# A change to a kernel

A Trainium2 kernel in raw Bass. Each change is traced through the code before it is run; then its result is given, and at the end why.

## The inputs

From the reference program:

~~~python
D_MODEL = 1024
BATCH = 1
SEQ = 512
DEPTH = 2
MEM_LEN = 256
D_FF = 2816
D_CONV = 512
CONV_WIDTH = 31
D_SGU = 512
SGU_GROUPS = 4
SGU_CHUNK = 128
SGU_GROUP_DIM = D_SGU // SGU_GROUPS
NSA_HEADS = 8
NSA_KV_GROUPS = 2
NSA_HEADS_PER_GROUP = NSA_HEADS // NSA_KV_GROUPS
NSA_HEAD_DIM = 64
CMP_LEN = 32
CMP_STRIDE = 16
SEL_BLOCK = 64
TOP_N = 16
WINDOW = 512
Q_BLOCK = 128
X_HEADS = 4
X_HEAD_DIM = 128
N_BRANCHES = 3
NEG_INF = -1e30
FORCE_SCORE = 1e4
EPS = 1e-6
COLS_CONV = 2 * D_CONV
COLS_SGU = 2 * D_SGU
COLS_Q = NSA_HEADS * NSA_HEAD_DIM
COLS_KV = 3 * 2 * NSA_KV_GROUPS * NSA_HEAD_DIM
COLS_NSA_GATE = NSA_HEADS * 3
COLS_MERGE = N_BRANCHES * D_MODEL
IN_COLS = COLS_CONV + COLS_SGU + COLS_Q + COLS_KV + COLS_NSA_GATE + COLS_MERGE
SPLITS = [COLS_CONV,
          COLS_CONV + COLS_SGU,
          COLS_CONV + COLS_SGU + COLS_Q,
          COLS_CONV + COLS_SGU + COLS_Q + COLS_KV,
          COLS_CONV + COLS_SGU + COLS_Q + COLS_KV + COLS_NSA_GATE]
~~~

The reference program's inputs, by name, type and shape:

~~~text
x: float32 [1, 512, 1024]
mem: float32 [1, 256, 1024]
norm_ffn1: float32 [2, 1024]
ffn1_wi: float32 [2, 1024, 5632]
ffn1_wo: float32 [2, 2816, 1024]
norm_mix: float32 [2, 1024]
w_in: float32 [2, 1024, 6424]
conv_w: float32 [2, 31, 512]
conv_b: float32 [2, 512]
conv_ln_g: float32 [2, 512]
conv_ln_b: float32 [2, 512]
conv_out: float32 [2, 512, 1024]
sgu_norm: float32 [2, 512]
sgu_ws: float32 [2, 4, 128, 128]
sgu_b: float32 [2, 4, 128]
sgu_out: float32 [2, 512, 1024]
nsa_q_norm: float32 [2, 64]
nsa_k_norm: float32 [2, 3, 64]
cmp_pe: float32 [2, 2, 32, 64]
cmp_w1: float32 [2, 2, 2048, 64]
cmp_w2: float32 [2, 2, 64, 64]
nsa_out: float32 [2, 512, 1024]
w_out: float32 [2, 1024, 1024]
norm_xattn: float32 [2, 1024]
mem_norm: float32 [2, 1024]
xq: float32 [2, 1024, 512]
xkv: float32 [2, 1024, 1024]
xq_norm: float32 [2, 128]
xk_norm: float32 [2, 128]
xo: float32 [2, 512, 1024]
norm_ffn2: float32 [2, 1024]
ffn2_wi: float32 [2, 1024, 5632]
ffn2_wo: float32 [2, 2816, 1024]
~~~

## The kernel

This version passes the check below. Parts that the changes do not touch are left out, as marked.

~~~python
from contextlib import ExitStack
import concourse.bass as bass
from concourse import mybir
F32 = mybir.dt.float32
F32R = mybir.dt.float32r
BF16 = mybir.dt.bfloat16
ALU = mybir.AluOpType
ACT = mybir.ActivationFunctionType
AX_X = mybir.AxisListType.X
P = 128
EPS = 1e-6
NEG = -1e30
def trunk(nc, x, mem, norm_ffn1, ffn1_wi, ffn1_wo, norm_mix, w_in, conv_w, conv_b, conv_ln_g,
# ... lines 14 to 16 left out
    _, T, D = x.shape
    L = norm_ffn1.shape[0]
    M = mem.shape[1]
    F = ffn1_wo.shape[1]
# ... lines 21 to 23 left out
    DH = nsa_q_norm.shape[1]
    XDH = xq_norm.shape[1]
    CMP_LEN = cmp_pe.shape[2]
# ... lines 27 to 32 left out
    KD = D // P
    KB = DC // P
    TT = T // P
# ... lines 36 to 56 left out
    U_XQ = U_WO + 8
    U_XO = U_XQ + 4
    U_F2 = U_XO + 4
    U = U_F2 + FFN
    assert U % 4 == 0
    ctx = ExitStack()
    with ctx:
        def sb(name, shape, dt=F32):
            return ctx.enter_context(nc.sbuf_tensor(name, shape, dt))
# ... lines 66 to 68 left out
        xT = sb("xT", [P, KD, T])
        gxH = sb("gxH", [P, KD, T], F32R)
        gxL = sb("gxL", [P, KD, T], F32R)
# ... lines 72 to 91 left out
        sacc = sb("sacc", [P, T])
        sq = sb("sq", [P, 2, T])
# ... lines 94 to 118 left out
        NP_ROWS = 126
        NPAR = NP_ROWS + 4 * CONV_W
        pall = sb("pall", [P, L + 1, NP_ROWS])
        cwt = sb("cwt", [P, P])
        par = sb("par", [P, NPAR])
# ... lines 124 to 134 left out
        xnat = big[:, :].rearrange("p (a d) -> p a d", a=TT)
# ... lines 136 to 150 left out
        ctab = convb[:, 0:4 * P].rearrange("p (a c) -> p a c", a=4)
        G_F1, G_MIX, G_X, G_MEM, G_F2 = 0, 8, 16, 24, 32
        P_CB, P_LG, P_LB, P_SG = 40, 44, 48, 52
        P_XQ, P_XK, P_NQ, P_NK, P_PE, P_CW = 56, 57, 58, 59, 62, NP_ROWS
        def col(c, rows=slice(0, P)):
            return par[rows, c:c + 1]
        pg = ctx.enter_context(nc.psum_tensor("pg", [P, 4, T], F32))
        pA = ctx.enter_context(nc.psum_tensor("pA", [P, 4, T], F32))
        pS, pT, pO = pA[:, 0:2, :], pA[:, 2, :], pA[:, 3, :]
# ... lines 160 to 165 left out
        def probs(s):
            w = T if s % 2 == 0 else T // 2
            at = 0 if s % 2 == 0 else 4 * T
# ... lines 169 to 217 left out
        def sig(name, per_layer, lead=0):
            rises[name] = (per_layer, lead)
            return ctx.enter_context(nc.semaphore(name))
        def risen(s, layer, n):
            per_layer, lead = rises[s.name]
            return layer * per_layer + (lead + n)
# ... lines 224 to 227 left out
        evac = sig("evac", U, 8)
        gx_h = sig("gx_h", 4 * KD)
        gx_l = sig("gx_l", 4 * KD)
        sq_done = sig("sq_done", 4 * KD)
        sq_used = sig("sq_used", 4 * KD, 2)
# ... lines 233 to 297 left out
        x_exp = sig("x_exp", 4)
        x_p = sig("x_p", 4)
        xpv = sig("xpv", 4)
        xo_h = sig("xo_h", 4)
        xo_l = sig("xo_l", 4)
        xo_mm = sig("xo_mm", 4)
        xo_ev = sig("xo_ev", 4)
        par_in = sig("par_in", 1)
        cw_tr = sig("cw_tr", 1)
# ... lines 307 to 313 stand in the diff
        fin_tr = ctx.enter_context(nc.semaphore("fin_tr"))
        fin0_tr = sig("fin0_tr", 0)
        fin0_cp = sig("fin0_cp", 0)
        fin_act = ctx.enter_context(nc.semaphore("fin_act"))
        fin_dve = ctx.enter_context(nc.semaphore("fin_dve"))
        FIN = (fin_act, fin_act, fin_dve, fin_act)
        def fin_count(n):
# ... lines 321 to 334 stand in the diff
                s = u % 2
                sp.wait_ge(split_l, risen(split_l, l, u - 1 + 4 * i))
                half = kt // 2
                for h in (1, 0):
                    sp.dma_start(raw[:, s, h * half:(h + 1) * half, :], src(h, half))\
                        .then_inc(landed[s], 16)
            def cols_of(w, c0):
                def src(h, half):
                    return k_rows(w)[:, h * half:(h + 1) * half, c0:c0 + P]
                return src
            def at_col(w, c0, width=P):
# ... lines 346 to 351 stand in the diff
                for j in range(4):
                    load_small(cwt[j * CONV_W:(j + 1) * CONV_W, :],
                               conv_w[l, :, j * P:(j + 1) * P])
                load_small(wsn[:, :, :], sgu_ws[l].rearrange("g t s -> t g s"))
                load_small(bbc[:, :, :].rearrange("p g t -> p (g t)"),
                           sgu_b[l].rearrange("g t -> (g t)").partition_broadcast(P))
                for half in range(2):
                    r = slice(half * DH, (half + 1) * DH)
                    for i in range(2):
                        rows = cmp_w1[l][i].rearrange("(j d) e -> d j e", d=DH)
                        for x in range(2):
                            load_small(w1[i][x][r, :, :], rows[:, x * HL:(x + 1) * HL, :])
                        load_small(w2[r, i, :], cmp_w2[l][i])
            def ffn(l, u, wi, wo, before_last=None):
                ft = 0
# ... lines 367 to 373 stand in the diff
                            unit(l, u + c, i, at_col(wi, c0))
                    u += 2 * n
                    rows_ = wo[ft * P:(ft + n) * P, :]
                    with sp.Fori(0, KD // 4) as i:
                        for c in range(4):
                            unit(l, u + c, i, at_col(rows_, i * (4 * P) + c * P), n)
                    u += KD
                    ft += n
            for l in range(L):
# ... lines 383 to 385 left out
                for j in range(4):
                    unit(l, U_CONV + 2 * j, 0, cols_of(win, j * P))
                    unit(l, U_CONV + 2 * j + 1, 0, cols_of(win, DC + j * P))
                for i in range(6):
                    unit(l, U_KV + i, 0, cols_of(win, C_KV + i * P))
                def pair_cols(j):
                    def src(h, half):
                        return k_rows(win)[:, :, C_Q + (j + 4 * h) * DH:C_Q + (j + 4 * h + 1) * DH]
                    return src
                def pair_loads(u, j):
                    sp.wait_ge(split_l, risen(split_l, l, u - 1))
                    for h in range(2):
                        sp.dma_start(raw[:, u % 2, :, h * DH:(h + 1) * DH],
                                     pair_cols(j)(h, 0)).then_inc(landed[u % 2], 16)
                pair_loads(U_Q0, 0)
                for j in range(4):
                    unit(l, U_SGU + j, 0, cols_of(win, C_SGU + DS + j * P))
                for j in range(4):
                    unit(l, U_SGU + 4 + j, 0, cols_of(win, C_SGU + j * P))
                pair_loads(U_Q1, 1)
                for i in range(2):
                    u = U_NG + i
                    sp.wait_ge(split_l, risen(split_l, l, u - 1))
                    for h in range(2):
                        k0 = 4 * i + 2 * h
                        sp.dma_start(raw[:, u % 2, 2 * h:2 * h + 2, :],
# ... lines 412 to 415 left out
                def gate(n):
                    c0 = C_MG + BRANCH[n // 8] * D + n % 8 * P
                    unit(l, gate_unit(n), 0, cols_of(win, c0))
                gate(0)
                gate(1)
                for n in range(24):
                    m, u = n % 8, branch_unit_of(n)
                    if n < 16:
                        unit(l, u, 0, cols_of((sgu_out, conv_out)[n // 8][l], m * P), KB)
                    else:
                        sp.wait_ge(split_l, risen(split_l, l, u - 1))
# ... lines 427 to 433 left out
                    if n == 18:
                        sp.wait_ge(st_mm, risen(st_mm, l, NSTEP))
# ... lines 436 to 448 left out
            sp.wait_ge(fin0_cp, 1)
            for hf in range(2):
                for a in range(TT):
                    cols = slice(hf * T, (hf + 1) * T)
                    if hf:
                        sp.wait_ge(FIN[a], fin_count(a))
                    sp.dma_start(out[0, a * P:(a + 1) * P, cols], xnat[:, a, cols])\
                      .then_inc(stored, 16)
            sp.wait_ge(stored, 16 * 2 * TT)
        @block.gpsimd
        def _(pool):
            pool.sem_inc(split_l, risen(split_l, 0, 0))
# ... lines 461 to 493 left out
            def low(l, s, i=0):
                n = rows_of(s)
                pool.wait_ge(split_h, risen(split_h, l, s + 1 + 4 * i))
                pool.tensor_tensor(wL[:, s % 4, 0:n, :], raw[:, s % 2, 0:n, :],
                                   wH[:, s % 4, 0:n, :].bitcast(F32), ALU.subtract)\
                                       .then_inc(split_l, 1)
# ... lines 500 to 503 left out
            for l in range(L):
                lows(l, 0, U_KV)
                k, o, term = 0, cacc[:, CT, :], wsn[:, :, :].rearrange("p g t -> p (g t)")
                for u in range(U_KV, U_XKV):
# ... lines 508 to 510 left out
                    for _ in range(0 if u < U_KV + 2 else 1 if u < U_G else 2):
# ... lines 512 to 517 left out
                        else:
# ... lines 519 to 521 left out
                            pool.tensor_tensor(o, o, term, ALU.add)
# ... lines 523 to 529 left out
        def _(pe):
            mm = pe.matmul
            def unit(l, u, i, kt, rh, rl, n=T, before=None, between=None):
                s = u % 4
                pe.wait_ge(split_l, risen(split_l, l, u + 1 + 4 * i))
                pe.wait_ge(evac, risen(evac, l, u - 3 + 4 * i))
                o = pg[:, s, 0:n]
                for k in range(kt):
                    if before:
                        before(k)
                    mm(o, wH[:, s, k, :], rh(k), start=(k == 0), stop=False)
                    if between:
                        between()
                    mm(o, wH[:, s, k, :], rl(k), start=False, stop=False)
                    if between:
                        between()
                    last = mm(o, wL[:, s, k, :], rh(k), start=False, stop=(k == kt - 1))
                    if k == kt - 1:
                        last.then_inc(unit_mm, 1)
                    if between:
                        between()
            def stat(l, s, weights, n=T):
                pe.wait_ge(stat_in, risen(stat_in, l, s + 1 if s < 6 else s))
                mm(pO[:, 0:n], weights[:, :], sacc[:, 0:n], start=True, stop=True)\
# ... lines 554 to 561 left out
            gH, gL = (lambda k: gxH[:, k, :]), (lambda k: gxL[:, k, :])
            def norm_ready(l, n):
                def before(k):
                    pe.wait_ge(gx_l, risen(gx_l, l, KD * n + k + 1))
                return before
            def ffn(l, u, f, n_norm, s_norm):
                ft = 0
                for ch, n in enumerate(CH):
                    first = 0
                    if ch == 0:
                        for c in range(4):
                            unit(l, u + c, 0, KD, gH, gL,
                                 before=norm_ready(l, n_norm) if c == 0 else None,
                                 between=within(14, lambda: stat(l, s_norm, ones))
# ... lines 576 to 581 stand in the diff
                            unit(l, u + c, i, KD, gH, gL)
                    u += 2 * n
                    def hid(k):
                        pe.wait_ge(hid_l, risen(hid_l, l, f * FT + ft + k + 1))
                    for m in range(KD):
                        unit(l, u + m, 0, n, lambda k: hH[:, k, :], lambda k: hL[:, k, :],
                             before=hid if m == 0 else None)
                        if f == 1 and l == L - 1 and ch == len(CH) - 1 and m == 5:
                            pe.wait_ge(evac, risen(evac, l, u + 4))
                            for a in range(TT):
                                for k in range(4):
                                    last = turn(pA[:, a, k * P:(k + 1) * P],
                                                xT[:, k, a * P:(a + 1) * P])
                            last.then_inc(fin0_tr, 1)
                    u += KD
                    ft += n
            def turn(dst, src, k=P):
# ... lines 599 to 616 stand in the diff
                    pe.wait_ge(t_free, risen(t_free, l, n + 1))
                    pe.wait_ge(evac, risen(evac, l, U_KV + 4 + 2 * n))
                    for a in range(TT):
                        last = turn(pT[:, a * P:(a + 1) * P], tb[:, n, a * P:(a + 1) * P])
                    last.then_inc(v_tr, 1)
                pe.wait_ge(small, risen(small, l, 16 * 18))
                turn(pA[:, 0, 0:4 * CONV_W], cwt[0:4 * CONV_W, :], 4 * CONV_W).then_inc(cw_tr, 1)
                unit(l, U_CONV, 0, KD, gH, gL, before=norm_ready(l, 1))
                unit(l, U_CONV + 1, 0, KD, gH, gL)
                unit(l, U_CONV + 2, 0, KD, gH, gL, between=within(6, lambda: stat(l, 1, ones)))
                for g in range(GROUPS):
                    last = turn(pT[:, g * P:(g + 1) * P], wsn[:, g, :])
                last.then_inc(ws_tr, 1)
                for j in range(3, 8):
                    unit(l, U_CONV + j, 0, KD, gH, gL)
                for j in range(4):
                    unit(l, U_KV + j, 0, KD, gH, gL)
                unit(l, U_KV + 4, 0, KD, gH, gL, between=within(6, lambda: stat(l, 2, bdon)))
                v_rows(0)
                unit(l, U_KV + 5, 0, KD, gH, gL)
# ... lines 637 to 642 left out
                unit(l, U_Q0, 0, KD, gH, gL, before=cmp_ready)
                for i in range(2):
                    for j in range(CMP_LEN):
                        for g in range(KVG):
                            r = slice(g * DH, (g + 1) * DH)
                            last = mm(pA[r, 2 + g, 32 * i:32 * i + NCMP],
                                      w1[i][j // HL][r, j % HL, :], blk[i][r, j, :],
                                      start=(j == 0), stop=(j == CMP_LEN - 1))
# ... lines 651 to 654 left out
                unit(l, U_SGU, 0, KD, gH, gL, before=cmp_mid)
                for g in range(KVG):
                    r = slice(g * DH, (g + 1) * DH)
                    mm(pA[r, 3, 0:NCMP], w2[r, 0, :], hc[r, 0, 0:NCMP], start=True, stop=True)
                for g in range(KVG):
                    r = slice(g * DH, (g + 1) * DH)
                    last = mm(pA[0:NCMP, 3 - g, P:P + DH], hc[r, 1, 0:NCMP],
                              w2[r, 1, :], start=True, stop=True)
                last.then_inc(cmp2, 1)
                def v_squares(k):
# ... lines 665 to 667 left out
                    last = mm(pO, ones[:, :], sq[:, k % 2, :], start=(k == 0), stop=(k == 3))
# ... lines 669 to 739 left out
                def turned(s, g):
# ... lines 741 to 747 left out
                    for x, (b, k) in enumerate(groups(s)[g]):
                        for e in range(KVG):
                            at = slice((2 * x + e) * P, (2 * x + e + 1) * P)
# ... lines 751 to 755 left out
                def values(s, g):
# ... lines 757 to 767 left out
                    for x, (b, k) in enumerate(groups(s)[g]):
                        for e in range(KVG):
                            at = slice((2 * x + e) * P, (2 * x + e + 1) * P)
# ... lines 771 to 839 left out
                for n in range(NS, 24):
# ... lines 841 to 843 left out
                    if n == 21:
                        pe.wait_ge(mem_sc, risen(mem_sc, l, 1))
                        for i in range(4):
                            for k in range(2):
                                for a in range(2):
                                    at = (2 * k + a) * P
# ... lines 850 to 855 left out
                def xv_turned(i):
                    pe.wait_ge(evac, risen(evac, l, U_XKV + 6 + 2 * i))
# ... lines 858 to 898 left out
                def x_scores(h):
# ... lines 900 to 903 left out
                    pe.wait_ge(evac, risen(evac, l, U_XQ + h + 1))
# ... lines 905 to 940 left out
                def xo_tile(m, ks):
                    s, at = (U_XO + m // 2) % 4, m % 2 * 4
                    o = pg[:, (U_XO + m) % 4, :]
                    if ks[0] == 0:
                        pe.wait_ge(split_l, risen(split_l, l, U_XO + m // 2 + 1))
                        if m < 4:
                            pe.wait_ge(evac, risen(evac, l, U_XO + m - 3))
                        else:
                            pe.wait_ge(xo_ev, risen(xo_ev, l, m - 3))
                    for k in ks:
                        mm(o, wH[:, s, at + k, :], hH[:, k, :], start=(k == 0), stop=False)
                        mm(o, wH[:, s, at + k, :], hL[:, k, :], start=False, stop=False)
                        last = mm(o, wL[:, s, at + k, :], hH[:, k, :], start=False, stop=(k == 3))
# ... lines 954 to 974 left out
            pe.wait_ge(evac, risen(evac, L, 0))
            for a in range(TT):
                for k in range(4):
                    last = turn(pg[:, a, k * P:(k + 1) * P], xT[:, 4 + k, a * P:(a + 1) * P])
                last.then_inc(fin_tr, 1)
        @block.scalar
        def _(act):
            made = [0]
            def copy(o, i, **kw):
                return act.activation(o, i, ACT.Copy, **kw)
            def split(l, u, i=0):
                s, n = u % 2, rows_of(u)
                act.wait_ge(landed[s], risen(landed[s], l, 32 * (u // 2 + 1) + 64 * i))
                if u in (U_F2, U_F2 + 1):
                    act.wait_ge(xo_mm, risen(xo_mm, l, 2 * (u - U_F2) + 2))
                elif u == U_F2 + 2:
                    act.wait_ge(unit_mm, risen(unit_mm, l, U_XO + 2))
                else:
                    act.wait_ge(unit_mm, risen(unit_mm, l, u - 3 + 4 * i))
                copy(wH[:, u % 4, 0:n, :], raw[:, s, 0:n, :]).then_inc(split_h, 1)
            def ahead(l, u, i=0):
                if u + 3 < (U + 2 if l < L - 1 else U):
                    assert made[0] == u + 3
                    made[0] += 1
                    split(l, u + 3, i)
            def gx_tile(k):
                return gxH[:, k, :]
            def norm(l, n, gain, dst, u0, late=False, lead=0):
                def high(k):
                    if u0 == U_XO and k < 4:
# ... lines 1005 to 1029 stand in the diff
                    for k in range(KD):
                        square(k)
            def root(l, s, dst, scale, n=T):
                act.wait_ge(stat_mm, risen(stat_mm, l, mm_index(s) + 1))
                act.activation(dst[:, 0:n], pO[:, 0:n], ACT.Sqrt, bias=eps[:, 0:1],
                               scale=scale).then_inc(stat_rt, 1)
            def ffn(l, u, last_norm, lead=0):
                for ch, n in enumerate(CH):
                    start = made[0]
                    with act.Fori(0, n // 2) as i:
                        for c in range(2):
                            ahead(l, u + 2 * c + lead, i)
                            act.wait_ge(evac, risen(evac, l, u + 2 * c + 1 + 4 * i))
                            act.activation(sil, tb[:, 0, :], ACT.Silu).then_inc(silu, 1)
                            ahead(l, u + 2 * c + 1 + lead, i)
                            act.wait_ge(evac, risen(evac, l, u + 2 * c + 2 + 4 * i))
                            copy(hH[:, bass.ds(i * 2 + c, 1), :].rearrange("p a t -> p (a t)"),
                                 hb).then_inc(hid_h, 1)
                    made[0] = start + 2 * n
                    u += 2 * n
                    if ch == len(CH) - 1 and last_norm:
                        norm(l, *last_norm, u, lead=lead)
                    else:
                        for m in range(KD):
                            ahead(l, u + m + lead)
                        if lead and ch == len(CH) - 1:
                            act.wait_ge(fin0_tr, risen(fin0_tr, l, 1))
                            for a in range(TT):
# ... lines 1058 to 1087 stand in the diff
                    act.activation(sil, tb[:, 1, :], ACT.Sigmoid).then_inc(conv_sig, 1)
                ahead(l, U_CONV)
                ahead(l, U_CONV + 1)
                root(l, 1, rstd, 1.0 / D)
                for j in range(4):
                    ahead(l, U_CONV + 2 * j + 2)
                    conv_gate(j)
                    ahead(l, U_CONV + 2 * j + 3)
                ahead(l, U_KV + 2)
                ahead(l, U_KV + 3)
                root(l, 2, rv, 1.0 / DH)
                ahead(l, U_KV + 4)
                ahead(l, U_KV + 5)
                root(l, 3, rv, 1.0 / DH)
                ahead(l, U_Q0)
                act.wait_ge(cmp1, risen(cmp1, l, 1))
                for g in range(KVG):
                    r = slice(g * DH, (g + 1) * DH)
                    last = act.activation(hc[r, :, 0:NCMP],
                                          pA[r, 2 + g, 0:64].rearrange("p (i n) -> p i n", i=2)
                                          [:, :, 0:NCMP], ACT.Silu)
                last.then_inc(cmp_act, 1)
                for j in range(8):
                    ahead(l, U_SGU + j)
                    if j == 1:
                        root(l, 4, rv, 1.0 / DH, NCMP)
                    if j == 3:
                        root(l, 5, rv, 1.0 / DH)
                    if j == 7:
                        root(l, 6, rv, 1.0 / DS)
                    act.wait_ge(evac, risen(evac, l, U_SGU + j + 1))
                    dst = vG[:, j, :] if j < 4 else uG[:, j - 4, :]
                    act.activation(dst, tb[:, j % 2, :], ACT.Gelu_apprx_tanh).then_inc(gelu, 1)
                    if 1 <= j < 5:
# ... lines 1122 to 1125 left out
                        act.activation(sq[:, k % 2, :], vG[:, k, :], ACT.Square).then_inc(vsq, 1)
                ahead(l, U_Q1)
                ahead(l, U_NG)
                ahead(l, U_NG + 1)
                root(l, 7, rv, 1.0 / DH)
                def v_out(c):
# ... lines 1132 to 1134 left out
                    copy(sq[:, c % 2, :], pT).then_inc(sg_cp, 1)
                def merge_gate(n):
                    t = tb[:, n % 2, :]
                    act.wait_ge(evac, risen(evac, l, gate_unit(n) + 1))
                    act.activation(t, t, ACT.Tanh, scale=0.5).then_inc(mg_sig, 1)
# ... lines 1140 to 1162 left out
                def turned_out(s, g):
# ... lines 1164 to 1169 left out
                    copy(pt[0:rows, n % RING, 0:m], pT[0:rows, 0:m]).then_inc(st_out, 1)
                def pair_high(j):
                    if j == 0:
                        copy(hH[:, BR["C"], :], qT[:, 0, :]).then_inc(c_h, 1)
                        return
                    act.wait_ge(pv, risen(pv, l, GRP[last_group(TT * j + TT - 1)] + 1))
                    copy(hH[:, BR["C"] + j, :], pO).then_inc(c_h, 1)
                def conv_high(k):
                    copy(hH[:, BR["A"] + k, :], cacc[:, k, :]).then_inc(br_h, 1)
# ... lines 1179 to 1182 left out
                act.activation(hb, sr, ACT.Tanh, scale=0.5).then_inc(ng_sig, 1)
# ... lines 1184 to 1192 left out
                for k in range(KB):
                    copy(hH[:, BR["B"] + k, :], uG[:, k, :]).then_inc(br_h, 1)
                weighted(0)
                merge_gate(0)
                for i in range(1, NS + 1):
                    n = len(groups(i - 1))
                    if i == 5:
                        act.wait_ge(pv, risen(pv, l, GRP[last_group(3)] + 1))
                        copy(qT[:, 0, :], pO).then_inc(o_st, 1)
# ... lines 1202 to 1245 left out
                def merged_high(m):
# ... lines 1247 to 1249 left out
                    copy(merged_tile(hH, gxH, m), mrg[:, m, :]).then_inc(m_h, 1)
                for m in range(8):
# ... lines 1252 to 1260 left out
                    if m == 3:
# ... lines 1262 to 1266 left out
                        act.activation(mst[:, :], mst[:, :], ACT.Sqrt, bias=eps[:, 0:1],
                                       scale=1.0 / D).then_inc(mem_st, 1)
                    if m == 6:
                        act.wait_ge(unit_mm, risen(unit_mm, l, gate_unit(23) + 1))
                        for i in range(4):
                            act.wait_ge(mem_tr, risen(mem_tr, l, i + 1))
                            for k in range(2):
                                kk = 2 * i + k
                                last = copy(memH[:, kk, :], pA[:, i, k * M:(k + 1) * M],
                                            scale=col(G_MEM + kk))
# ... lines 1277 to 1288 left out
                def x_square(h):
                    act.wait_ge(evac, risen(evac, l, U_XQ + h + 1))
                    if h >= 2:
                        act.wait_ge(xst_mm, risen(xst_mm, l, XSTEP["z", h - 2] + 1))
                    act.activation(sq[:, h % 2, :], qT[:, h, :], ACT.Square).then_inc(x_sq, 1)
# ... lines 1294 to 1305 left out
                def x_turned_out(h, a):
# ... lines 1307 to 1309 left out
                    copy(xpt[:, a, :], pT).then_inc(xst_out, 1)
                def x_high(h):
                    act.wait_ge(xpv, risen(xpv, l, h + 1))
                    copy(hH[:, h, :], pO).then_inc(xo_h, 1)
# ... lines 1314 to 1326 left out
                ahead(l, U_XQ + 3)
# ... lines 1328 to 1330 left out
                ahead(l, U_XO)
# ... lines 1332 to 1342 left out
                ahead(l, U_XO + 1)
                ahead(l, U_XO + 2)
                norm(l, 3, G_F2, gx_tile, U_XO, True)
                ahead(l, U_F2)
                root(l, 15, rstd, 1.0 / D)
                act.wait_ge(par_in, risen(par_in, l, 2))
                ffn(l, U_F2, (4, G_F1, gx_tile) if l < L - 1 else None, 1)
            for a in range(TT):
                if FIN[a] is fin_act:
                    act.wait_ge(fin_tr, a + 1)
                    copy(xnat[:, a, T:2 * T], pg[:, a, :]).then_inc(fin_act, 1)
        @block.vector
        def _(dve):
            TTt, TS, STT = dve.tensor_tensor, dve.tensor_scalar, dve.scalar_tensor_tensor
            def ready(l, u, i=0):
                dve.wait_ge(unit_mm, risen(unit_mm, l, u + 1 + 4 * i))
                return pg[:, u % 4, :]
            def scaled(dst, l, u, by=None):
                bank = ready(l, u)
                return TTt(dst, bank, rstd[:, :] if by is None else by, ALU.mult).then_inc(evac, 1)
            def stat_given(s):
                dve.drain().then_inc(stat_in, 1)
# ... lines 1365 to 1368 left out
            def norm(l, n, dH, dL, gain, update, late=False):
                def low(k):
                    dve.wait_ge(gx_h, risen(gx_h, l, KD * n + k + 1))
                    STT(dL(k), xT[:, k, :], col(gain + k), dH(k).bitcast(F32),
                        ALU.mult, ALU.subtract).then_inc(gx_l, 1)
                def add(k):
                    if k:
                        dve.drain()
                    dve.wait_ge(sq_done, risen(sq_done, l, KD * n + k + 1))
                    if k == 0:
# ... lines 1379 to 1399 stand in the diff
            def gx_low(k):
                return gxL[:, k, :]
            def residual(l, u, by):
                def update(k):
                    bank = ready(l, u + k)
                    STT(xT[:, k, :], bank, by, xT[:, k, :], ALU.mult, ALU.add).then_inc(evac, 1)
                return update
            def ffn(l, u, f, last_norm):
                ft = 0
                for ch, n in enumerate(CH):
                    with dve.Fori(0, n // 2) as i:
                        for c in range(2):
                            hid = f * FT + ft + c + 1 + 2 * i
                            bank = ready(l, u + 2 * c, i)
                            TTt(tb[:, 0, :], bank, rstd[:, :], ALU.mult).then_inc(evac, 1)
                            dve.wait_ge(silu, risen(silu, l, hid))
                            TTt(sr, sil, rstd[:, :], ALU.mult)
                            dve.drain()
                            bank = ready(l, u + 2 * c + 1, i)
                            TTt(hb, bank, sr, ALU.mult).then_inc(evac, 1)
# ... lines 1420 to 1422 left out
                            TTt(hL[:, slot, :].rearrange(flat), hb,
                                hH[:, slot, :].rearrange(flat).bitcast(F32),
                                ALU.subtract).then_inc(hid_l, 1)
                    u += 2 * n
                    if ch == len(CH) - 1 and last_norm:
                        norm(l, *last_norm, residual(l, u, 0.5))
                    else:
                        for m in range(KD):
                            residual(l, u, 0.5)(m)
                    u += KD
                    ft += n
            for j in range(PAIRS):
                for e in range(KVG):
                    dve.memset(islope[e * DH:(e + 1) * DH, j:j + 1],
                               float(DH) ** -0.5 / slope[j + 4 * e])
# ... lines 1438 to 1449 stand in the diff
                   ALU.mult)
            def par_of(n):
                dve.tensor_copy(par[:, 0:NP_ROWS], pall[:, bass.ds(n, 1), :]
# ... lines 1453 to 1465 stand in the diff
                root_of(l, 1, rstd)
                def squares(src, n=T):
                    dve.drain()
                    TTt(sacc[:, 0:n], src, src, ALU.mult)
                    stat_given(None)
                def normed(l, s, x_, g, n=T):
                    root_of(l, s, rv, n)
                    return STT(x_, x_, g, rv[:, 0:n], ALU.mult, ALU.mult)
                taps = [0] * KB
                inputs = []
                banks, held = [pA[:, 1, :], pA[:, 0, :]], {}
                def conv(count, last_held=False):
                    while count and any(taps[j] < CONV_W for j in inputs):
                        for j in [j for j in inputs if taps[j] < CONV_W][:2]:
# ... lines 1480 to 1488 left out
                            w = col(P_CW + j * CONV_W + k)
                            if k == 0:
                                TS(to, cin[:, j, 0:T], w, col(P_CB + j), ALU.mult, ALU.add)
                            else:
                                STT(to, cin[:, j, k:k + T], w, o, ALU.mult, ALU.add)
# ... lines 1494 to 1499 left out
                def conv_input(j):
                    dve.wait_ge(conv_sig, risen(conv_sig, l, j + 1))
                    TTt(cin[:, j, CONV_W - 1:TP], tb[:, 0, :], sil, ALU.mult)
# ... lines 1503 to 1508 left out
                for j in range(4):
                    scaled(tb[:, 0, :], l, U_CONV + 2 * j)
                    if j == 0:
                        dve.wait_ge(ws_tr, risen(ws_tr, l, 1))
                        TTt(wsT[:, :, :], pT[:, :].rearrange("p (g t) -> p g t", g=4),
                            bass.AP(tensor=tri[:, :].tensor, offset=tri[:, :].offset,
                                    ap=[tri[:, :].ap[0], [0, 4], [1, P]]), ALU.mult)\
# ... lines 1516 to 1586 left out
                TTt(sr, sr, hb, ALU.add).then_inc(ng_in, 1)
# ... lines 1588 to 1595 left out
                def maxes_c(j):
# ... lines 1597 to 1611 left out
                    TTt(t, t, m, ALU.add).then_inc(c_nb, 1)
                def weigh_c(j):
# ... lines 1614 to 1627 left out
                    TTt(t, t, w, ALU.mult).then_inc(c_in, 1)
# ... lines 1629 to 1642 left out
                def weigh(s):
# ... lines 1644 to 1650 left out
                    TTt(wv[:, s % 2, :, :], wv[:, s % 2, :, :], g, ALU.mult).then_inc(wt_in, 1)
# ... lines 1652 to 1659 left out
                def branch(n):
# ... lines 1661 to 1664 left out
                    STT(t, tb[:, n % 2, :], 1.0, bank, ALU.add, ALU.mult).then_inc(evac, 1)
# ... lines 1666 to 1671 left out
                def low(name, first, part=range(KB)):
                    src = uG if name == "B" else cacc
                    for k in part:
                        dve.wait_ge(br_h, risen(br_h, l, first + k + 1))
                        TTt(hL[:, BR[name] + k, :], src[:, k, :],
                            hH[:, BR[name] + k, :].bitcast(F32), ALU.subtract).then_inc(br_l, 1)
                def pair_low(j):
                    dve.wait_ge(c_h, risen(c_h, l, j + 1))
                    TTt(hL[:, BR["C"] + j, :], qT[:, 0, :] if j == 0 else pO,
                        hH[:, BR["C"] + j, :].bitcast(F32), ALU.subtract).then_inc(c_l, 1)
# ... lines 1682 to 1689 left out
                TS(cmp0, cmp0, valid[:, 0:1], None, ALU.mult).then_inc(t_free, 1)
# ... lines 1691 to 1798 left out
                def merged_low(m):
                    dve.wait_ge(m_h, risen(m_h, l, m + 1))
                    TTt(merged_tile(hL, gxL, m), mrg[:, m, :],
                        merged_tile(hH, gxH, m).bitcast(F32), ALU.subtract).then_inc(m_l, 1)
# ... lines 1803 to 1828 left out
                for h in range(8):
# ... lines 1830 to 1832 left out
                    dve.tensor_copy(dst, bank[:, 0:M]).then_inc(evac, 1)
# ... lines 1834 to 1849 left out
                dve.tensor_copy(vx[:, :, 2:4, :],
                                pT.rearrange("p (a h c) -> p a h c", a=2, h=2)).then_inc(xv_cp, 1)
                norm(l, 2, lambda k: xnorm_tile(hH, gxH, k), lambda k: xnorm_tile(hL, gxL, k), G_X,
                     residual(l, U_WO, 0.5))
                def x_query(h):
                    bank = ready(l, U_XQ + h)
                    dve.tensor_copy(qT[:, h, :], bank).then_inc(evac, 1)
# ... lines 1857 to 1865 left out
                def x_max(h):
# ... lines 1867 to 1874 left out
                    TTt(xb[:, h, :], xnm[:, h, :], xsc[:, h, :], ALU.mult).then_inc(x_b, 1)
# ... lines 1876 to 1884 left out
                def x_low(h):
                    dve.wait_ge(xo_h, risen(xo_h, l, h + 1))
                    TTt(hL[:, h, :], pO, hH[:, h, :].bitcast(F32), ALU.subtract).then_inc(xo_l, 1)
# ... lines 1888 to 1907 left out
                def xo_update(k):
                    if k < 4:
                        dve.wait_ge(xo_mm, risen(xo_mm, l, k + 1))
                    else:
                        dve.wait_ge(unit_mm, risen(unit_mm, l, U_XO + k - 3))
                    TTt(xT[:, k, :], pg[:, (U_XO + k) % 4, :], xT[:, k, :], ALU.add)\
                        .then_inc(xo_ev if k < 4 else evac, 1)
# ... lines 1915 to 1919 left out
            for a in range(TT):
                if FIN[a] is fin_dve:
                    dve.wait_ge(fin_tr, a + 1)
                    dve.tensor_copy(xnat[:, a, T:2 * T], pg[:, a, :]).then_inc(fin_dve, 1)
# ... lines 1924 to 1927 left out
def kernel(**inputs):
# ... lines 1929 to 1939 left out
    shape = arrays["in_x"].shape
# ... lines 1941 to 1944 left out
~~~

## The check

Each version is built for the chip and then run in the instruction-level simulator with its race detector on. The run must end, and the outputs must be finite and agree with the reference within bounds. A version can fail by a data race, a semaphore race, a deadlock, NaN or inf, wrong values, a read of memory that it has not written, or a refusal by the build. The simulator fills memory that was never written with NaN and refuses most reads of bytes that still belong to an earlier tile.

## Change 1, to the kernel above

~~~diff
--- before.py
+++ after.py
@@ -307,7 +307,11 @@
         q_ok = sig("q_ok", PAIRS)
         xk_ok = sig("xk_ok", 2)
         consts = ctx.enter_context(nc.semaphore("consts"))
-        pro_ld = ctx.enter_context(nc.semaphore("pro_ld"))
+        pro_ld = [ctx.enter_context(nc.semaphore(f"pro_ld{i}")) for i in range(2)]
+        pro_gain = ctx.enter_context(nc.semaphore("pro_gain"))
+        gain_tr = ctx.enter_context(nc.semaphore("gain_tr"))
+        gain_in = ctx.enter_context(nc.semaphore("gain_in"))
+        par_tr = ctx.enter_context(nc.semaphore("par_tr"))
         pro_par = ctx.enter_context(nc.semaphore("pro_par"))
         pro_tr = ctx.enter_context(nc.semaphore("pro_tr"))
         pro_cp = ctx.enter_context(nc.semaphore("pro_cp"))
@@ -321,14 +325,14 @@
             return FIN[:n + 1].count(FIN[n])
         stored = ctx.enter_context(nc.semaphore("stored"))
         pconst = ctx.enter_context(nc.semaphore("pconst"))
+        def first_bank(k):
+            return pg[:, k, :] if k < 4 else pA[:, k - 4, :]
         block = ctx.enter_context(nc.Block())
         BR = {"B": 4, "A": 0, "C": 4}
         CT = 0
         BRANCH = (1, 0, 2)
         @block.sync
         def _(sp):
-            for a in range(TT):
-                sp.dma_start(xnat[:, a, :], x[0, a * P:(a + 1) * P, :]).then_inc(pro_ld, 16)
             def k_rows(w):
                 return w.rearrange("(k p) c -> p k c", p=P)
             def unit(l, u, i, src, kt=KD):
@@ -346,6 +350,22 @@
                 def src(h, half):
                     return k_rows(w)[:, h * half:(h + 1) * half, bass.ds(c0, width)]
                 return src
+            def param_loads():
+                for g, at in ((norm_mix, G_MIX), (norm_xattn, G_X),
+                              (mem_norm, G_MEM), (norm_ffn2, G_F2), (conv_b, P_CB),
+                              (conv_ln_g, P_LG), (conv_ln_b, P_LB), (sgu_norm, P_SG),
+                              (xq_norm, P_XQ), (xk_norm, P_XK)):
+                    n = g.shape[1] // P
+                    sp.dma_start(ctab[at:at + n, 0:L, :], g.rearrange("l (a b) -> a l b", b=P))\
+                        .then_inc(pro_par, 16)
+                for half in range(2):
+                    cols = slice(half * DH, (half + 1) * DH)
+                    for g, at in ((nsa_q_norm.rearrange("l (a c) -> a l c", a=1), P_NQ),
+                                  (nsa_k_norm.rearrange("l a c -> a l c"), P_NK),
+                                  (cmp_pe.rearrange("l i a c -> i a l c")[0], P_PE),
+                                  (cmp_pe.rearrange("l i a c -> i a l c")[1], P_PE + CMP_LEN)):
+                        n = g.shape[0]
+                        sp.dma_start(ctab[at:at + n, 0:L, cols], g).then_inc(pro_par, 16)
             def small_loads(l):
                 def load_small(dst, src):
                     sp.dma_start(dst, src).then_inc(small, 16)
@@ -367,7 +387,20 @@
                 for ch, n in enumerate(CH):
                     if before_last and ch == len(CH) - 1:
                         before_last(l)
-                    with sp.Fori(0, n // 2) as i:
+                    first = 0
+                    if l == 0 and u == 0:
+                        unit(l, 0, 0, cols_of(wi, 0))
+                        for hf in range(2):
+                            for a in range(TT):
+                                cols = slice(hf * T, (hf + 1) * T)
+                                sp.dma_start(xnat[:, a, cols], x[0, a * P:(a + 1) * P, cols])\
+                                    .then_inc(pro_ld[hf], 16)
+                        unit(l, 1, 0, cols_of(wi, F))
+                        param_loads()
+                        unit(l, 2, 0, cols_of(wi, P))
+                        unit(l, 3, 0, cols_of(wi, F + P))
+                        first = 1
+                    with sp.Fori(first, n // 2) as i:
                         for c in range(4):
                             a, b = divmod(c, 2)
                             c0 = i * (2 * P) + (b * F + (ft + a) * P)
@@ -576,6 +609,12 @@
                                  if c == 1 and s_norm else None)
                             if c == 1 and s_norm == 0:
                                 stat(l, s_norm, ones)
+                            if c == 2 and l == 0 and f == 0:
+                                pe.wait_ge(pro_par, 16 * (10 + 8))
+                                for j in range(L):
+                                    last = turn(pT[:, j * P:j * P + NP_ROWS],
+                                                ctab[0:NP_ROWS, j, :], NP_ROWS)
+                                last.then_inc(par_tr, 1)
                         first = 1
                     with pe.Fori(first, n // 2) as i:
                         for c in range(4):
@@ -599,18 +638,17 @@
                 return pe.transpose(dst, src, ident[0:k, 0:k])
             pe.sem_inc(unit_mm, risen(unit_mm, 0, 0))
             pe.wait_ge(consts, 1)
-            pe.wait_ge(pro_ld, 16 * TT)
+            pe.wait_ge(pro_gain, 16)
+            turn(pT[:, 0:KD], ctab[0:KD, 0, :], KD).then_inc(gain_tr, 1)
             for k in range(KD):
-                if k >= 4:
-                    pe.wait_ge(pro_cp, k - 4 + 1)
+                if k % 4 == 0:
+                    pe.wait_ge(pro_ld[k // 4], 16 * TT)
+                if k == 6:
+                    pe.wait_ge(gain_in, 1)
                 for a in range(TT):
-                    last = turn(pg[:, k % 4, a * P:(a + 1) * P], xnat[:, a, k * P:(k + 1) * P])
+                    last = turn(first_bank(k)[:, a * P:(a + 1) * P],
+                                xnat[:, a, k * P:(k + 1) * P])
                 last.then_inc(pro_tr, 1)
-                if k == 4:
-                    pe.wait_ge(pro_par, 16 * (11 + 8))
-                    for l in range(L):
-                        last = turn(pT[:, l * P:l * P + NP_ROWS], ctab[0:NP_ROWS, l, :], NP_ROWS)
-                    last.then_inc(pro_tr, 1)
             for l in range(L):
                 ffn(l, 0, 0, 0, 0)
                 def v_rows(n):
@@ -1005,25 +1043,19 @@
                         act.wait_ge(xo_ev, risen(xo_ev, l, k + 1))
                     elif u0 == U_XO:
                         act.wait_ge(evac, risen(evac, l, u0 + k - 3))
-                    elif u0 is None:
-                        act.wait_ge(pro_cp, k + 1)
                     else:
                         act.wait_ge(evac, risen(evac, l, u0 + k + 1))
                     copy(dst(k), xT[:, k, :], scale=col(gain + k)).then_inc(gx_h, 1)
                 def square(k):
                     act.wait_ge(sq_used, risen(sq_used, l, KD * n + k - 1))
                     act.activation(sq[:, k % 2, :], xT[:, k, :], ACT.Square).then_inc(sq_done, 1)
-                if u0 is None:
-                    for k in range(KD):
-                        high(k)
                 for k in range(KD):
-                    if u0 is not None:
-                        if u0 == U_XO:
-                            if k == 6:
-                                ahead(l, U_XO + 3)
-                        else:
-                            ahead(l, u0 + k + lead)
-                        high(k)
+                    if u0 == U_XO:
+                        if k == 6:
+                            ahead(l, U_XO + 3)
+                    else:
+                        ahead(l, u0 + k + lead)
+                    high(k)
                     if not late:
                         square(k)
                 if late:
@@ -1058,30 +1090,27 @@
                                 last = copy(xnat[:, a, 0:T], pA[:, a, :])
                             last.then_inc(fin0_cp, 1)
                     u += KD
-            for g, at in ((norm_ffn1, G_F1), (norm_mix, G_MIX), (norm_xattn, G_X),
-                          (mem_norm, G_MEM), (norm_ffn2, G_F2), (conv_b, P_CB),
-                          (conv_ln_g, P_LG), (conv_ln_b, P_LB), (sgu_norm, P_SG),
-                          (xq_norm, P_XQ), (xk_norm, P_XK)):
-                n = g.shape[1] // P
-                act.dma_start(ctab[at:at + n, 0:L, :], g.rearrange("l (a b) -> a l b", b=P))\
-                  .then_inc(pro_par, 16)
-            for half in range(2):
-                cols = slice(half * DH, (half + 1) * DH)
-                for g, at in ((nsa_q_norm.rearrange("l (a c) -> a l c", a=1), P_NQ),
-                              (nsa_k_norm.rearrange("l a c -> a l c"), P_NK),
-                              (cmp_pe.rearrange("l i a c -> i a l c")[0], P_PE),
-                              (cmp_pe.rearrange("l i a c -> i a l c")[1], P_PE + CMP_LEN)):
-                    n = g.shape[0]
-                    act.dma_start(ctab[at:at + n, 0:L, cols], g).then_inc(pro_par, 16)
+            act.dma_start(ctab[G_F1:G_F1 + KD, 0:L, :],
+                          norm_ffn1.rearrange("l (a b) -> a l b", b=P)).then_inc(pro_gain, 16)
             act.wait_ge(consts, 1)
             split(0, 0)
-            split(0, 1)
-            act.wait_ge(par_in, 1)
-            norm(0, 0, G_F1, gx_tile, None)
+            act.wait_ge(gain_in, 1)
+            for k in range(KD):
+                if k == 4:
+                    split(0, 1)
+                act.wait_ge(pro_tr, k + 1)
+                copy(gxH[:, k, :], first_bank(k), scale=col(G_F1 + k)).then_inc(gx_h, 1)
+                copy(xT[:, k, :], first_bank(k)).then_inc(pro_cp, 1)
+            act.drain()
+            for k in range(KD):
+                act.wait_ge(sq_used, risen(sq_used, 0, k - 1))
+                act.activation(sq[:, k % 2, :], xT[:, k, :], ACT.Square).then_inc(sq_done, 1)
             for l in range(L):
                 split(l, 2)
                 made[0] = 3
                 root(l, 0, rstd, 1.0 / D)
+                if l == 0:
+                    act.wait_ge(par_in, 1)
                 ffn(l, 0, (1, G_MIX, gx_tile))
                 def conv_gate(j):
                     act.wait_ge(evac, risen(evac, l, U_CONV + 2 * j + 2))
@@ -1379,21 +1408,15 @@
                         dve.tensor_copy(sacc[:, :], sq[:, 0, :]).then_inc(sq_used, 1)
                     else:
                         TTt(sacc[:, :], sacc[:, :], sq[:, k % 2, :], ALU.add).then_inc(sq_used, 1)
-                if update:
-                    for k in range(KD):
-                        update(k)
-                        if k >= 1:
-                            low(k - 1)
-                        if k >= 2 and not late:
-                            add(k - 2)
-                    low(KD - 1)
-                    for k in range(0 if late else KD - 2, KD):
-                        add(k)
-                else:
-                    for k in range(KD):
-                        low(k)
-                    for k in range(KD):
-                        add(k)
+                for k in range(KD):
+                    update(k)
+                    if k >= 1:
+                        low(k - 1)
+                    if k >= 2 and not late:
+                        add(k - 2)
+                low(KD - 1)
+                for k in range(0 if late else KD - 2, KD):
+                    add(k)
                 stat_given(None)
             def gx_high(k):
                 return gxH[:, k, :]
@@ -1438,12 +1461,24 @@
             dve.memset(pall[:, L, :], 0.0)
             dve.sem_inc(sq_used, risen(sq_used, 0, 0))
             dve.wait_ge(consts, 1)
+            dve.wait_ge(gain_tr, 1)
+            dve.tensor_copy(par[:, G_F1:G_F1 + KD], pT[:, 0:KD])
+            dve.drain().then_inc(gain_in, 1)
+            dve.sem_inc(evac, risen(evac, 0, 0) - 4)
             for k in range(KD):
-                dve.wait_ge(pro_tr, k + 1 if k < 5 else k + 2)
-                if k == 5:
-                    dve.tensor_copy(par[:, 0:NP_ROWS], pT[:, 0:NP_ROWS]).then_inc(par_in, 1)
-                dve.tensor_copy(xT[:, k, :], pg[:, k % 4, :]).then_inc(pro_cp, 1)
-            dve.drain().then_inc(evac, risen(evac, 0, 0))
+                dve.wait_ge(pro_cp, k + 1)
+                STT(gxL[:, k, :], first_bank(k), col(G_F1 + k), gxH[:, k, :].bitcast(F32),
+                    ALU.mult, ALU.subtract).then_inc(gx_l, 1)
+                if k < 4:
+                    dve.drain().then_inc(evac, 1)
+            for k in range(KD):
+                dve.drain()
+                dve.wait_ge(sq_done, k + 1)
+                if k == 0:
+                    dve.tensor_copy(sacc[:, :], sq[:, 0, :]).then_inc(sq_used, 1)
+                else:
+                    TTt(sacc[:, :], sacc[:, :], sq[:, k % 2, :], ALU.add).then_inc(sq_used, 1)
+            stat_given(None)
             def gains():
                 TS(g8[:, 0:PAIRS], islope[:, :], col(P_NQ), None, ALU.mult)
                 TS(g8[:, PAIRS:PAIRS + 1], col(P_XQ), col(P_XK), float(XDH) ** -0.5, ALU.mult,
@@ -1453,13 +1488,16 @@
                                 .rearrange("p a c -> p (a c)")).then_inc(par_in, 1)
                 dve.drain()
                 gains()
-            norm(0, 0, gx_high, gx_low, G_F1, None)
-            for l in range(1, L):
-                dve.tensor_copy(pall[:, l, :], pT[:, l * P:l * P + NP_ROWS])
-            gains()
-            dve.drain()
             for l in range(L):
                 root_of(l, 0, rstd)
+                if l == 0:
+                    dve.wait_ge(par_tr, 1)
+                    dve.tensor_copy(par[:, KD:NP_ROWS], pT[:, KD:NP_ROWS]).then_inc(par_in, 1)
+                    for j in range(1, L):
+                        dve.tensor_copy(pall[:, j, :], pT[:, j * P:j * P + NP_ROWS])
+                    dve.drain()
+                    gains()
+                    dve.drain()
                 ffn(l, 0, 0, (1, gx_high, gx_low, G_MIX))
                 dve.wait_ge(cw_tr, risen(cw_tr, l, 1))
                 dve.tensor_copy(par[:, NP_ROWS:NPAR], pA[:, 0, 0:4 * CONV_W])
~~~

### Trace

1. Hunks in order.
- Semaphores: `pro_ld` becomes a pair; `pro_gain`, `gain_tr`, `gain_in`, `par_tr` are new.
- `first_bank(k)` names the four `pg` banks, then the four `pA` banks (6 is `pT`, 7 is `pO`).
- SP: the `x` loads move behind unit 0 and split into column halves; `param_loads` goes between units 1 and 2; `Fori` starts at `first`.
- PE `ffn`: parameter transposes into `pT` follow unit 2.
- PE prologue: gain transpose into `pT`, then eight tiles into eight banks.
- ACT `norm`: the `u0 is None` branch goes. The ACT prologue now writes `gxH` and `xT` from PSUM, squares, and waits `par_in` later.
- DVE `norm`: the no-update branch goes. The DVE prologue writes `par[:, 0:8]`, `gxL`, `evac` and the sums; the remaining `par`, `pall` and `gains` move to layer 0 after `root_of`.

2. SP addressing. Is the peeled trip the same as trip 0 of the loop? `c0 = i * (2 * P) + (b * F + (ft + a) * P)` with i=0, ft=0 gives 0, F, P, F+P. The peeled units use 0, F, P, F+P. The guard `l == 0 and u == 0` holds only in the first chunk, since `u += 2 * n` moves on. `first = 0` is reset per chunk. The loop resumes at i=1 with `u - 1 + 4 * i`, so unit 4 waits as before. Equal.

3. DMA counts. Each `pro_ld[hf]` receives TT=4 DMAs, 64 in all, and PE waits `16 * TT` = 64, the whole total. Half 0 is columns 0..511, tiles 0..3; half 1 is tiles 4..7, matching `pro_ld[k // 4]`. `pro_par` gets 10 + 2*4 = 18 DMAs and the wait is `16 * (10 + 8)`. `pro_gain` gets one. The Trainium skill warns about DMAs in flight on one semaphore when an intermediate value is awaited; every wait here is for the full sum.

4. Are all 126 rows of `ctab` written before the transposes? Rows 0-7 come by `pro_gain` (PE waited 16 at the top). Then 8, 16, 24, 32 carry 8 rows each to 39; 40, 44, 48, 52 carry 4 each to 55; 56 and 57 one each; 58 `P_NQ`, 59-61 `P_NK`, 62-93 and 94-125 from `cmp_pe`. Both 64-column halves of the last four groups are loaded. The gain transpose reads only rows 0-7. Complete.

5. Does `ctab`, inside `convb`, live too long now? PE reads it after unit 2 rather than before all units. The first ffn results (`tb`, `sil`, `hb`, `hH`) are produced after DVE enters `ffn(l, 0, 0, ...)`, which follows `dve.wait_ge(par_tr, 1)`. ACT's `Silu` waits on `evac` from that same DVE code. The prologue writes before it include those to `xT`, `gxH`, `gxL`, `sq`, `sacc`, `par` and the weight splits. The other views of `convb` are in left-out lines, but the ffn temporaries are held behind `par_tr` in any case.

6. Prologue banks. Tile k goes to bank k once, so PE needs no reuse wait except bank 6, where the gain columns sat: DVE copies `pT[:, 0:KD]`, then `dve.drain().then_inc(gain_in, 1)`, and PE has `if k == 6: pe.wait_ge(gain_in, 1)`. ACT reads bank k after `pro_tr` k+1, with its two copies in a row. DVE reads bank k after `pro_cp` k+1, which sits on the second copy. Trip 0: `pro_tr` 1, then `pro_cp` 1, then DVE. Trip 7: 8, 8. Thus PE, ACT and DVE never occupy one bank together.

7. Does `pro_cp` also cover the `gxH` write that DVE reads? That copy precedes the `xT` copy on ACT. The Trainium skill's PSUM page calls ScalarE's queue strict FIFO and says engine-attached updates fire on completion. The later copy completing therefore covers the earlier one for DVE. PE reads `gxH` only after `gx_l`, which is downstream of the same wait.

8. Bank reuse by units. `evac` lead is 8, so `dve.sem_inc(evac, risen(evac, 0, 0) - 4)` gives 4. Drains after k=0..3 make 5, 6, 7, 8. Unit 0 waits `u - 3`, that is 8-3=5: bank 0 read by DVE, and by ACT before it. Units 1, 2, 3 wait 6, 7, 8. Unit 4 waits 9, the first ffn evacuation. DVE alone raises `evac` here, so the sum is unambiguous.
Is `pO` or `pT` overwritten early? Unit 0's `norm_ready` reaches `gx_l` 8 before the stat of unit 1 or the parameter transposes, so banks 6 and 7 have been read.

9. Parameters on the engines. ACT's scale `col(G_F1 + k)` is read after `gain_in`, raised by a drain following the `par[:, 0:8]` write. DVE's own read of `col` follows that drain; the Trainium skill warns that a same-engine scalar read without a wait may be stale, and the explicit drain with increment covers it. Later `par[:, KD:NP_ROWS]` touches columns 8..125, disjoint. `gains()` follows a drain. ACT's `par_in` 1 precedes its first use of `G_MIX`. `par_in` still rises once there, so the later `risen(par_in, l, 2)` is unchanged.
PE next writes `pT` for `wsn`, after units that wait on `evac` from ffn work placed behind these copies.

10. Does the new `par_tr` wait close a cycle? DVE stops before any ffn evacuation; PE must reach the end of unit 2. Unit 2 needs `evac` 7 and `split_l` for 3 units. ACT issues `split(l, 2)` before `root`, needing `landed[0]` 64, whose SP loads wait on the low of unit 0; `split(0, 0)` came first. `split(0, 1)` at k=4 needs SP's unit 1, which waits only on the initial `split_l`. The stat of unit 1 needs the DVE sums, which need ACT's squares; neither needs `par_tr`. ACT then waits `par_in`, and only afterwards `ahead` splits unit 3, which PE meets after its transposes. SP issues `param_loads` before it waits for unit 2. The chain ends.

11. Squares and sums. `sq_used` starts at 2; ACT waits 2+k-1: 1, 2, 3, ..., 8. Trip 2 waits 3, one DVE use of slot 0. Trip 7 waits 8, six uses. DVE gives 8 and `sq_done` gives 8, as layer counts need. ACT reads its own `xT` after `act.drain()`. The DVE sum drains each trip, and `stat_given(None)` raises `stat_in` to the 1 that the stat awaits.

12. Operand legality and values. The DVE `STT` has one PSUM tensor, `first_bank(k)`, and one SBUF tensor, within the Trainium skill's limit of a single PSUM tensor input. ACT may read PSUM. `gxL` is x*gain minus the rounded `gxH`, as before. Transposes stay fp32: `[8,128]` to `[128,8]` with `ident[0:8, 0:8]`. DVE residuals on `xT` follow `pro_cp` 8 and all `sq_done`. The removed branches lose no caller among the printed lines; some callers are left out.

13. Weighing. No fault was found. The riskiest new access is the late parameter transposing into `pT`: its overwrite is closed by unit 0's `gx_l` waits, its source by `pe.wait_ge(pro_par, 16 * (10 + 8))`, and its progress by standing before unit 3. Residual risk lies in left-out aliases of `convb` and `big`. The forecast is a pass.

Verdict before the run: it passes the check (chance of passing: 87 in 100).

### Result

The version passed the check. It also gave the right result on a Trainium2 chip.

## Why change 1 passed

A near version failed with a data race:

~~~text
PsumBankConflict: PSUM bank conflict (core 0): DVE READ(pg) and the earlier Activation READ(pg) both use PSUM bank 0, partitions 0-31, and nothing orders them: the earlier instruction is Activation instruction #4 and engine DVE is only synchronized with Activation instructions through #3.
Prior Instruction I-14442 : ACT Activation out=[dt.float32@xT_set:[[4096, 128], [1, 512]]] in=[dt.float32@pg_set:[[2048, 128], [1, 512]], 0, 1, 0] func=ActivationFunctionType.Copy  update:S[pro_cp]++1
[cut]
~~~

From that version to this one:

~~~diff
--- before.py
+++ after.py
@@ -1467,9 +1467,8 @@
             dve.sem_inc(evac, risen(evac, 0, 0) - 4)
             for k in range(KD):
-                dve.wait_ge(gx_h, k + 1)
+                dve.wait_ge(pro_cp, k + 1)
                 STT(gxL[:, k, :], first_bank(k), col(G_F1 + k), gxH[:, k, :].bitcast(F32),
                     ALU.mult, ALU.subtract).then_inc(gx_l, 1)
                 if k < 4:
-                    dve.wait_ge(pro_cp, k + 1)
                     dve.drain().then_inc(evac, 1)
             for k in range(KD):
~~~

The easiest place to break is the PSUM bank that ACT and DVE both read in the new prologue. For tile k, ACT issues `copy(gxH[:, k, :], first_bank(k), ...)` raising `gx_h`, then `copy(xT[:, k, :], first_bank(k))` raising `pro_cp`. DVE's `STT(gxL[:, k, :], first_bank(k), ...)` reads the same bank.

The passing version waits `dve.wait_ge(pro_cp, k + 1)` before that `STT`. `pro_cp` rises on the second ACT copy, so both ACT reads are over; the strict FIFO queue that the PSUM page gives ScalarE puts the `gxH` copy first.

The near version waited only `gx_h`, raised by the first copy, and put the `pro_cp` wait after the `STT`, for k < 4 alone. Its message says so: DVE READ(pg) conflicts in bank 0 with Activation instruction #4, printed as the Copy into `xT_set` that updates `pro_cp`, while DVE is synchronized only through #3. The message names the ACT instruction; the DVE one is likely the `STT` at k=0.

The deciding rule, from the PSUM page and the message, is that two engines may not be unordered on one bank and quadrant, reads against reads included. The page measured such read pairs raising the collision error on trn2. No chip run of the near version is shown; the passing one was right on a chip.

The trace in hindsight. The forecast was right. Step 6 decided it: "DVE reads bank k after `pro_cp` k+1, which sits on the second copy"; step 7 covered the `gxH` read. The counts in step 11 hold: for "Trip 2 waits 3, one DVE use of slot 0" the wait is `risen(sq_used, 0, k - 1)`, 2 + 2 - 1 = 3, and `sq_used` starts at 2, so one use is right; "Trip 7 waits 8, six uses" is also right. Step 5 rested on left-out views of `convb`, as it said, and step 12 on left-out callers of `norm`; the pass settles both for the tested run. The closing step ranked the `pT` transposes as riskiest, whereas the near version broke at the shared bank read.

To carry over. When two engines are made to read one PSUM bank directly, check that the second engine's wait covers the first engine's last read of that bank, not only the read that makes the value it needs.
